# A change to a kernel

A Trainium2 kernel in raw Bass. Each change is traced through the code before it is run; then its result is given, and at the end why.

## The inputs

From the reference program:

~~~python
D_MODEL = 1024
BATCH = 1
SEQ = 1024
DEPTH = 1
RW_HEAD_DIM = 64
RW_WIDTH = D_MODEL // 2
RW_HEADS = RW_WIDTH // RW_HEAD_DIM
RW_DECAY_RANK = 64
RW_ICLR_RANK = 64
RW_GATE_RANK = 128
RW_GN_EPS = 64e-5
RET_QK_DIM = 64
RET_QK_WIDTH = D_MODEL // 2
RET_HEADS = RET_QK_WIDTH // RET_QK_DIM
RET_V_DIM = 2 * RET_QK_DIM
RET_V_WIDTH = RET_HEADS * RET_V_DIM
RET_CHUNK = 128
ROPE_BASE = 10000.0
RET_GN_EPS = 1e-5
D_FF = 2816
CONV_WIDTH = 3
RMS_EPS = 1e-6
RW_SIZES = (RW_WIDTH, RW_WIDTH, RW_WIDTH, RW_DECAY_RANK, RW_ICLR_RANK, RW_GATE_RANK)
RET_SIZES = (RET_QK_WIDTH, RET_QK_WIDTH, RET_V_WIDTH, RET_V_WIDTH)
RW_COLS = sum(RW_SIZES)
RET_COLS = sum(RET_SIZES)
IN_SIZES = (RW_COLS, RET_COLS, D_MODEL, D_MODEL)
IN_COLS = sum(IN_SIZES)
D_MIX = D_MODEL
D_POOL = D_MIX // 2
POOL_WINDOWS = (2, 4, 8, 16)
N_POOL_GROUPS = len(POOL_WINDOWS)
POOL_GROUP = D_POOL // N_POOL_GROUPS
HEAD_DIM = 64
D_ATTN = D_MIX - D_POOL
N_HEADS = D_ATTN // HEAD_DIM
N_KV_HEADS = 2
def setup_inputs(seed=0):
    out = dict(first_inputs(seed))
    for name, value in second_inputs(seed + 1).items():
        if name != "x":
            out[name + "_2"] = value
    return out
def setup_inputs(seed=0):
    import zlib
    import numpy as np
    out = dict(_drawn_inputs(seed))
    spreads = {}
    factors = {'rw_w2': 8.0, 'rw_lnx_b': 8.0, 'ffn_conv_b': 6.138, 'attn_sinks_2': 8.0}
    for name, (base, spread) in spreads.items():
        noise = np.random.default_rng([zlib.crc32(name.encode()), seed]).standard_normal(out[name].shape)
        drawn = base * np.exp(spread * noise) if base else spread * noise
        out[name] = jnp.asarray(drawn.astype(out[name].dtype))
    for name, factor in factors.items():
        out[name] = (out[name] * factor).astype(out[name].dtype)
    return out
~~~

## The kernel

This version passes the check below. Parts that the changes do not touch are left out, as marked.

~~~python
from contextlib import ExitStack
import numpy as np
import concourse.bass as bass
from concourse import mybir
F32 = mybir.dt.float32
F32R = mybir.dt.float32r
I32 = mybir.dt.int32
ALU = mybir.AluOpType
ACT = mybir.ActivationFunctionType
AX_X = mybir.AxisListType.X
P = 128
T = 1024
HALF = 512
D = 1024
KT = D // P
FF = 2816
FT = FF // P
PAIRS = 4
CH = 64
GROUPS = 4
LEVELS = 6
NB = T // P
# ... lines 23 to 39 left out
SPLIT_BEFORE = {"yrw": 0, "yret": 4, "merged": 12, "cat": 20}
M_ID, M_CENT, M_BLK, M_STRICT, M_INCL, M_LOW0T, M_LVL = 0, 1, 2, 3, 4, 5, 6
NMAT = M_LVL + LEVELS
M_CENT_RET = NMAT
LATER = 10
B_LORA, T_LORA = 0, 0
B_RW, T_RW = 2, 2
RW_B, RW_T = 4 + LATER, 6 + LATER
B_BRW, T_BRW = B_RW + RW_B * PAIRS, T_RW + RW_T * PAIRS
B_MRG, T_MRG = B_BRW + KT, T_BRW + KT
B_OUT, T_OUT = B_MRG + KT, T_MRG + KT
# ... lines 51 to 59 left out
def build(nc, xt, pos, w, par, mats, ret_tab, att_bias, pool_w, out):
    later_d = nc.dram_tensor("later_scratch", [48, P, T], F32).ap()
    yrw_d = nc.dram_tensor("yrw_scratch", [P, PAIRS, T], F32).ap()
    rot_d = nc.dram_tensor("rotary_scratch", [P // 4, 4, T], F32).ap()
    h_d = nc.dram_tensor("h_scratch", [P, KT, T], F32).ap()
    with ExitStack() as ctx:
        base = [((nc.sbuf_base + 31) // 32) * 32]
        def at(name, offset, shape, dt=F32):
            return nc.alloc_sbuf_tensor_at(name, shape, dt, offset=offset)
# ... lines 69 to 85 left out
        xhi = sb("xhi", [P, KT, T], F32R)
        xlo = sb("xlo", [P, KT, T], F32R)
        arena = base[0]
        assert arena + 28 * 4096 <= nc.sbuf_usable_end, (arena + 28 * 4096, nc.sbuf_usable_end)
        def tiles(name, i, shape, dt=F32):
            return at(name, arena + 4096 * i, shape, dt)
        def m(i):
            return mat[:, i, :]
# ... lines 94 to 98 left out
        psg = [ctx.enter_context(nc.psum_tensor(f"psg{b}", [P, T], F32)) for b in range(2)]
        psa = ctx.enter_context(nc.psum_tensor("psa", [P, 2, HALF], F32))
        psb = ctx.enter_context(nc.psum_tensor("psb", [P, 2, HALF], F32))
# ... lines 102 to 105 left out
        def sem(name):
            if name not in sems:
                sems[name] = ctx.enter_context(nc.semaphore(name))
            return sems[name]
# ... lines 110 to 112 left out
        g_full = sem("g_full")
        g_free = [sem("g_free0"), sem("g_free1")]
# ... lines 115 to 129 left out
        R, K, V, KK, SG, A, CS, E1, EN, G, BON = (
            tiles(f"rw_{n}", 8 + i, [P, T]) for i, n in enumerate("R K V KK SG A CS E1 EN G BON".split()))
# ... lines 132 to 135 left out
        VT = at("rw_VT", s_at, [P, 4, CH])
        Z = at("rw_Z", s_at + 1024, [P, 4, P])
        GH = at("rw_GH", s_at + 3072, [P, 4, P])
        XM = at("rw_XM", s_at + 5120, [P, 4, P], F32R)
        G0 = at("rw_G0", s_at + 7168, [P, 4, P], F32R)
        ZH = at("rw_ZH", s_at + 9216, [P, 4, P], F32R)
        e_at = arena + 15 * 4096
        RT = at("rw_RT", e_at, [P, 2, P])
        PT = at("rw_PT", e_at + 1024, [P, 2, P])
        ST = at("rw_ST", e_at + 2048, [P, 2, CH])
        YB = EN
        DG = R
        BE, KE = A, CS
# ... lines 149 to 167 stand in the diff
        oy = tiles("oy", 8, [P, 2, KT, HALF])
        osq = [tiles("osq0", 14, [P, 2, HALF]), tiles("osq1", 0, [P, 2, HALF])]
        osum = [tiles("osum0", 15, [P, 2, HALF]), tiles("osum1", 1, [P, 2, HALF])]
# ... lines 171 to 176 left out
        dy = at("dy", x_at, [P, KT, T])
        dh = at("dh", x_at + 32768, [P, KT, T])
# ... lines 179 to 200 left out
        def h_sum(h, j):
            return (psb[:, 0, :], psb[:, 1, :], psa[:, 1 - h, :])[j % 3]
        block = ctx.enter_context(nc.Block())
        @block.sync
        def _(sp):
            def stream(first, end, shift):
                with sp.Fori(first // 2, end // 2) as i:
                    for u in range(2):
# ... lines 209 to 215 stand in the diff
        @block.gpsimd
        def _(pool):
            pool.sem_inc(w_ready, 2)
            def split_block(i, u, width=D):
                pool.wait_ge(w_landed[u], 16 * i + 16)
                pool.wait_ge(w_used, 2 * i + u + 1)
                pool.sem_inc(go, 1)
# ... lines 223 to 230 left out
            def add_squares(name, sq, acc):
                pool.wait_ge(sem(name + "_sq"), 2)
                pool.tensor_tensor(acc[:, :], sq[:, 0, :], sq[:, 1, :], ALU.add).then_inc(sem(name + "_added"), 2)
                for j in range(2, KT):
                    pool.drain()
# ... lines 236 to 241 stand in the diff
                for u in range(2):
                    pool.wait_ge(sem("w_high"), 2 * i + u + 1)
                    pool.sem_inc(go, 1)
# ... lines 245 to 250 left out
            for j in BY_POOL:
                pool.wait_ge(sem("y_scaled"), j + 1)
                pool.tensor_tensor(y2[:, j, :], y2[:, j, :], h2[:, j, :], ALU.add).then_inc(sem("y_pool"), 1)
        @block.tensor
        def _(pe):
            pe.sem_inc(w_used, 1)
            def product(n, t, slot, b, use, rhs_hi, rhs_lo, kts=KT, col=0, first=True, other=None):
                pe.wait_ge(w_ready, n + 3)
                ps = other if other is not None else psg[b][:, :]
                if other is None:
                    pe.wait_ge(g_free[b], use + 1)
                for half in range(2):
                    cols = slice(half * HALF, (half + 1) * HALF)
                    for k in range(kts):
# ... lines 265 to 269 left out
                        pe.matmul(ps[:, cols], whi[:, slot, w_cols], rhs_lo(k, cols), start=False, stop=False)
                        mm = pe.matmul(ps[:, cols], wlo[:, slot, w_cols], rhs_hi(k, cols),
                                       start=False, stop=(k == kts - 1))
                mm.then_inc(g_full, 1)
            def x_h(k, cols):
                return xhi[:, k, cols]
            def x_l(k, cols):
                return xlo[:, k, cols]
            def sum_rows(ps, which, src):
                for half in range(2):
# ... lines 280 to 286 stand in the diff
                        w_cols = slice(k * P, (k + 1) * P)
                        mm = pe.matmul(psg[u][:, cols], whi[:, u, w_cols], xhi[:, k, cols], start=(k == 0), stop=False)
                        if begins and half == 0:
                            mm.then_inc(w_used, 1)
                        pe.matmul(psg[u][:, cols], whi[:, u, w_cols], xlo[:, k, cols], start=False, stop=False)
                        mm = pe.matmul(psg[u][:, cols], wlo[:, u, w_cols], xhi[:, k, cols],
                                       start=False, stop=(k == KT - 1))
                    if k == KT - 1:
                        mm.then_inc(g_full, 1)
                def ready(u):
                    pe.wait_ge(w_ready, b0 + u + 3)
# ... lines 298 to 303 stand in the diff
                    if j >= 0:
                        if j == 0:
                            ready(1)
                        feature(1, j)
                if not early:
                    ready(1)
                for k in range(early, KT):
                    if late and k == KT - 2:
                        pe.wait_ge(sem(late[0] + "_added"), KT)
                        token_sums(late[1]).then_inc(sem("norm_tot"), 1)
                    feature(1, k, begins=(k == early))
                if late:
                    pe.wait_ge(sem("norm_exp"), NORM[late[0]] + 1)
                    spread(late[2]).then_inc(sem("norm_rep"), 1)
# ... lines 318 to 356 left out
            with pe.Fori(0, PAIRS) as i:
                def later_products():
                    for f in range(LATER):
# ... lines 360 to 362 left out
                        slot, ps = f % 2, psg[j % 2]
# ... lines 364 to 386 left out
                for j in range(3, 6):
                    hi, lo = (ta_hi, ta_lo) if j < 5 else (sg_hi, sg_lo)
                    product(B_RW + RW_B * i + 3, T_RW + j, 1, j % 2, 8 * i + 1 + j // 2, lambda k, c, s=hi: s[:, c],
                            lambda k, c, s=lo: s[:, c], kts=1, col=(j - 3) * P, first=(j == 3),
                            other=flat(psb) if j == 4 else None)
# ... lines 392 to 402 left out
                for g in range(GROUPS):
# ... lines 404 to 407 left out
                    for tt in range(2):
                        tl = 2 * g + tt
                        for h in range(2):
                            rows = slice(h * CH, h * CH + CH)
# ... lines 412 to 430 left out
                    pe.wait_ge(sem("tr_act"), 8 * i + 2 * g + 2)
# ... lines 432 to 477 left out
                    pe.wait_ge(sem("gh_ready"), 4 * i + g + 1)
# ... lines 479 to 485 left out
                    for tt in range(2):
                        psy = bank[0] if tt == 0 else bank[3]
                        for h in range(2):
                            q, rows = 2 * tt + h, slice(h * CH, h * CH + CH)
                            pe.matmul(psy[rows, 0:P], GH[:, q, CH:P], SC[:, q, P:2 * P], start=True, stop=False)
                            pe.matmul(psy[rows, 0:P], VT[:, q, :], SC[:, q, 512:640], start=False, stop=False)
                        for c in range(2):
# ... lines 493 to 497 left out
                            for h in range(2):
                                q, rows = 2 * tt + h, slice(h * CH, h * CH + CH)
# ... lines 500 to 506 left out
                            for h in range(2):
                                rows = slice(h * CH, h * CH + CH)
# ... lines 509 to 511 left out
                            for h in range(2):
                                rows = slice(h * CH, h * CH + CH)
# ... lines 514 to 527 left out
            def branch_products():
                for j in range(KT):
                    pe.wait_ge(w_ready, B_BRW + j + 3)
                    if j:
                        pe.wait_ge(sem("br_free"), j)
                    else:
                        pe.wait_ge(g_free[0], T_BRW // 2 + 1)
                        pe.wait_ge(sem("op_split"), SPLIT_BEFORE["yrw"] + PAIRS)
                    for half in range(2):
                        cols = slice(half * HALF, (half + 1) * HALF)
                        for k in range(PAIRS):
# ... lines 539 to 544 left out
                            pe.matmul(psg[0][:, cols], whi[:, j % 2, w_cols], xlo[:, k, cols], start=False, stop=False)
                            yield
                            mm = pe.matmul(psg[0][:, cols], wlo[:, j % 2, w_cols], xhi[:, k, cols],
                                           start=False, stop=(k == PAIRS - 1))
                            if half == 1 and k == PAIRS - 1:
                                mm.then_inc(g_full, 1)
                            yield
            branch = branch_products()
            def fill_branch(k):
                for _ in range(k):
                    next(branch)
            psb_t = psb[:].rearrange("p a (b c) -> p (a b) c", c=P)
            psa_t = psa[:].rearrange("p a (b c) -> p (a b) c", c=P)
# ... lines 558 to 577 stand in the diff
                token_sums(RE[h]).then_inc(sem("rgn_sum"), 1)
            def ret_spread(p, h):
                pe.wait_ge(sem("rgn_exp"), 2 * p + h + 1)
                spread(RE[h]).then_inc(sem("rgn_rep"), 1)
            ret_values(0, 0)
# ... lines 583 to 590 stand in the diff
                                       RVT[:, h, c, :], start=True, stop=True)
                mm.then_inc(sem("kv_full"), 1)
                if p:
                    pe.wait_ge(sem("yret_done"), 2 * p)
                else:
                    pe.wait_ge(sem("rqd"), 1)
                for c in range(NB):
                    for h in range(2):
                        rows = slice(h * CH, h * CH + CH)
                        mm = pe.matmul((psa_t, psc_t)[h][:, c, :], q_k[rows, 1, c * P:c * P + P],
# ... lines 601 to 607 stand in the diff
                    pe.wait_ge(sem("rs_ready"), 2 * p + h + 1)
                    for c in range(NB):
                        pe.matmul(out_t[h][:, c, :], RVT[:, h, c, :], RP[h][:, c, :], start=(c % 4 == 0), stop=False)
# ... lines 611 to 617 stand in the diff
                fill_branch(12)
                ret_sums(p, 0)
                fill_branch(12)
                ret_spread(p, 0)
                fill_branch(12)
                if p + 1 < PAIRS:
                    ret_values(p + 1, 0)
                pe.wait_ge(sem("yret_done"), 2 * p + 1)
# ... lines 626 to 639 stand in the diff
            def out_ready(n):
                pe.wait_ge(w_ready, B_OUT + n + 3)
                pe.wait_ge(g_free[n % 2], T_OUT // 2 + 1 + max(0, n // 2 - 1))
            def out_block(n, ks=range(KT), begins=0):
                h = n // KT
                mm = half_block(out_dst(n), n % 2, ks, lambda k: mhi[:, h, k, :], lambda k: mlo[:, h, k, :], begins)
                if ks[-1] == KT - 1:
                    mm.then_inc(g_full, 1)
            out_ready(0)
            for k in range(KT):
                pe.wait_ge(sem("op_split"), SPLIT_BEFORE["merged"] + k + 1)
# ... lines 651 to 686 left out
            mm.then_inc(g_full, 1)
# ... lines 688 to 777 left out
            def scores(n):
# ... lines 779 to 783 left out
                for h in range(2):
                    rows = slice(h * CH, h * CH + CH)
# ... lines 786 to 820 left out
            streamed(B_O2, T_O2, sem("op_split"), SPLIT_BEFORE["cat"])
# ... lines 822 to 824 left out
        def _(v):
            tt, ts, stt = v.tensor_tensor, v.tensor_scalar, v.scalar_tensor_tensor
            MUL, ADD, SUB = ALU.mult, ALU.add, ALU.subtract
# ... lines 828 to 858 left out
            def split_low(name, src, hi, lo, n):
                for j in range(n):
                    v.wait_ge(sem("op_high"), SPLIT_BEFORE[name] + j + 1)
                    tt(lo[:, j, :], src[:, j, :], hi[:, j, :].bitcast(F32), SUB).then_inc(sem("op_split"), 1)
# ... lines 863 to 908 left out
            with v.Fori(0, PAIRS) as i:
# ... lines 910 to 956 left out
                for g in range(GROUPS):
# ... lines 958 to 964 left out
                    tt(SC[:, :, 0:P], SC[:, :, 0:P], many(M_ID, 4), ADD).then_inc(sem("at_unit"), 1)
                    for t2 in range(2):
                        v.wait_ge(sem("tr_full"), 8 * i + 2 * g + t2 + 1)
                        for c in range(2):
                            rows = slice(c * CH, c * CH + CH)
# ... lines 970 to 992 left out
                    stt(GH[:, :, :], bank[2].rearrange("p (q c) -> p q c", q=4), -1.0, G0[:, :, :].bitcast(F32),
                        MUL, SUB).then_inc(sem("gh_ready"), 1)
# ... lines 995 to 1006 left out
                tt(YB[:, :], YB[:, :], flat(psa), MUL).then_inc(sem("gn_nrm"), 1)
                v.wait_ge(sem("gn_aff"), i + 1)
                tt(YB[:, :], YB[:, :], BON[:, :], ADD)
                v.drain()
                tt(YB[:, :], YB[:, :], G[:, :], MUL).then_inc(sem("yrw_done"), 1)
            def by_token(t):
# ... lines 1013 to 1045 stand in the diff
                for c in range(1, NB - 1):
                    v.drain()
                    mm = stt(RS[:, c + 1, :], RS[:, c, :], par_col("cdecay", p), psn(psb)[:, c, :], MUL, ADD)
                mm.then_inc(sem("r_states"), 1)
# ... lines 1050 to 1061 stand in the diff
                    ts(sm[:, cols], psa[:, 0, 0:HALF:CH], 1.0 / P, 1e-5, MUL, ADD).then_inc(sem("rgn_ms"), 1)
                    v.wait_ge(sem("rgn_sd"), 2 * p + h + 1)
                    v.reciprocal(sm[:, cols], sm[:, cols])
                    v.drain()
                    v.tensor_copy(by_token(RE[h]), sm[:, cols].unsqueeze(2).broadcast_to([P, NB, P])
                                  ).then_inc(sem("rgn_exp"), 1)
                    v.wait_ge(sem("rgn_rep"), 2 * p + h + 1)
                    tt(RGS[:, h, :], RGS[:, h, :], flat(psa), MUL)
# ... lines 1070 to 1078 stand in the diff
                   ).then_inc(sem("op_split"), 1)
            def by_half(t):
                return t.rearrange("p (a c) -> p a c", a=2)
            v.sem_inc(sem("mg_done"), 2)
            for j in range(KT):
# ... lines 1084 to 1088 left out
                v.wait_ge(g_full, T_MRG + j + 1)
                tt(mgt[:, u, :], mgt[:, u, :], psg[u][:, :], MUL).then_inc(g_free[u], 1)
# ... lines 1091 to 1093 left out
            def residual(y, gain, x, h, next_gain, nth):
                for j in range(KT + 1):
# ... lines 1096 to 1099 left out
                    if j:
                        v.wait_ge(sem("norm_high"), KT * nth + j)
                        stt(xlo[:, j - 1, :], h[:, j - 1, :], par_col(next_gain, j - 1),
                            xhi[:, j - 1, :].bitcast(F32), MUL, SUB).then_inc(sem("norm_split"), 1)
            def half_cols(h):
                return slice(h * HALF, (h + 1) * HALF)
            def half_root(name, h):
# ... lines 1107 to 1111 left out
                v.tensor_copy(osum[h][:, 1, :].rearrange("p (n c) -> p n c", c=P),
                              sm[:, 0:4].unsqueeze(2).broadcast_to([P, 4, P])).then_inc(sem("norm_exp"), 1)
# ... lines 1114 to 1182 left out
            def second_halves(q):
                v.wait_ge(g_full, T_UP + q + 1)
                ps = (psa[:, 0, :], psb[:, 0, :], psb[:, 1, :], psa[:, 1, :])[q]
# ... lines 1186 to 1247 left out
            for g in range(4):
# ... lines 1249 to 1252 left out
                src, dst = pu, ps2
                for k in range(g + 1):
# ... lines 1255 to 1258 left out
                    src, dst = dst, (ps4 if dst is ps2 else ps2)
# ... lines 1260 to 1348 left out
        def _(s):
            act = s.activation
            SIG, SQ, CP, IDN, SQRT, EXP = ACT.Sigmoid, ACT.Square, ACT.Copy, ACT.Identity, ACT.Sqrt, ACT.Exp
# ... lines 1352 to 1363 left out
            def high(name, src, hi, n):
                for j in range(n):
                    act(hi[:, j, :], src[:, j, :], CP).then_inc(sem("op_high"), 1)
# ... lines 1367 to 1397 left out
                            ).then_inc(sem("rot_stored"), 16)
            for b in range(2):
                s.sem_inc(sem(f"stored{b}"), 16)
            s.sem_inc(sem("yrw_stored"), 16)
            s.wait_ge(sem("rot_stored"), 64)
            with s.Fori(0, PAIRS) as i:
# ... lines 1404 to 1423 left out
                act(G[:, :], psg[1][:, :], CP).then_inc(g_free[1], 1)
# ... lines 1425 to 1429 left out
                s.wait_ge(sem("yrw_stored"), 16 * i + 16)
# ... lines 1431 to 1433 left out
                for g in range(GROUPS):
                    s.wait_ge(sem("at_unit"), 4 * i + g + 1)
                    act(ATH[:, :, :], SC[:, :, 0:P], CP).then_inc(sem("at_hi"), 1)
                    for t2 in range(2):
                        s.wait_ge(sem("tr_dve"), 8 * i + 2 * g + t2 + 1)
                        act(VT[:, 2 * t2:2 * t2 + 2, :], bank[t2][:, 256:384].rearrange("p (h d) -> p h d", h=2), CP)
                        act(Z[:, 2 * t2:2 * t2 + 2, 0:CH], bank[t2][:, 384:512].rearrange("p (h d) -> p h d", h=2), CP
                            ).then_inc(sem("tr_act"), 1)
# ... lines 1442 to 1445 left out
                    act(ZH[:, :, :], Z[:, :, :], CP).then_inc(sem("z_ready"), 1)
                    for lv in range(1, LEVELS - 1):
                        s.wait_ge(sem("m_full"), 16 * i + 4 * g + lv)
                        act(M[:, :, :], bank[3].rearrange("p (q c) -> p q c", q=4), CP).then_inc(sem("m_act"), 1)
# ... lines 1450 to 1452 left out
                    act(G0[:, :, :], bank[3].rearrange("p (q c) -> p q c", q=4), CP).then_inc(sem("g0_ready"), 1)
                    for t2 in range(2):
                        tl = 2 * g + t2
                        for c in range(2):
                            step = 4 * g + 2 * t2 + c
                            s.wait_ge(sem("s_full"), 16 * i + step + 1)
                            act(ST[:, (step + 1) % 2, :], bank[1 + c][:, 0:CH], CP).then_inc(sem("s_new"), 1)
                        s.wait_ge(sem("y_full"), 8 * i + tl + 1)
                        act(YB[:, tl * P:tl * P + P], (bank[0] if t2 == 0 else bank[3])[:, 0:P], CP
# ... lines 1462 to 1464 left out
                act(TM[:, :], YB[:, :], SQ).then_inc(sem("hd_sq"), 1)
# ... lines 1466 to 1468 left out
                act(YB[:, :], YB[:, :], IDN, scale=pp[:, 8:9], bias=pp[:, 9:10]).then_inc(sem("gn_aff"), 1)
                put_later(9)
# ... lines 1471 to 1495 stand in the diff
            def gate_sigmoid(p):
# ... lines 1497 to 1503 stand in the diff
                s.wait_ge(g_full, T_BRW + j + 1)
# ... lines 1505 to 1532 stand in the diff
                s.wait_ge(sem("ro_full"), 2 * p + 2)
# ... lines 1534 to 1555 stand in the diff
                s.wait_ge(sem("mg_done"), j + 3)
                act(mhi[:, :, j, :], merged[:, :, j, :], CP).then_inc(sem("op_high"), 1)
            for j in range(KT):
                u = j % 2
                s.wait_ge(sem("mg_done"), j + 1)
                for buf, row in ((mgr, S_GRW), (mgt, S_GRET), (mbr, S_BRW)):
                    s.dma_start(buf[:, u, :], later_d[row + j]).then_inc(sem(f"mg_in{u}"), 16)
                s.wait_ge(sem(f"mg_in{u}"), 48 * (j // 2) + 48)
                act(mgr[:, u, :], mgr[:, u, :], SIG)
                act(mgt[:, u, :], mgt[:, u, :], SIG).then_inc(sem("mg_sig"), 1)
# ... lines 1566 to 1569 left out
            def evacuate(t0, name, y, sq):
                with s.Fori(0, KT // 2) as i:
                    for u in range(2):
                        s.wait_ge(sem(name + "_added"), 2 * i + u + 1)
                        s.wait_ge(g_full, t0 + 2 * i + u + 1)
                        s.sem_inc(go, 1)
                        act(sq[:, u, :], psg[u][:, :], SQ).then_inc(sem("tile_sq"), 1)
                        act(y[:, bass.ds(2 * i + u, 1), :].rearrange("p a t -> p (a t)"), psg[u][:, :], CP
                            ).then_inc(g_free[u], 1)
            def evacuate_half(n):
                h, j = n // KT, n % KT
                src = psg[n % 2][:, (n // 2 % 2) * HALF:(n // 2 % 2 + 1) * HALF]
                s.wait_ge(g_full, T_OUT + n + 1)
                if j > 1:
                    s.wait_ge(sem("out_added"), n - 1)
                act(osq[h][:, j % 2, :], src, SQ).then_inc(sem("tile_sq"), 1)
                act(oy[:, h, j, :], src, CP).then_inc(g_free[n % 2], 1)
# ... lines 1587 to 1740 left out
                s.dma_start(out[:, j, :], y2[:, j, :]).then_inc(sem("stored"), 16)
            s.wait_ge(sem("stored"), 16 * KT)
def constants():
    i = np.arange(P)
    t, s = i[:, None], i[None, :]
    mats = np.zeros((NMAT + 1, P, P), np.float32)
    mats[M_ID] = np.eye(P)
    same = (t // CH) == (s // CH)
    mats[M_CENT] = np.eye(P) - same / CH
    mats[M_CENT_RET] = np.eye(P) - 1 / P
    mats[M_BLK] = same
    mats[M_STRICT] = same & (t < s)
    mats[M_INCL] = same & (t <= s)
# ... lines 1754 to 1761 left out
    for p in range(PAIRS):
        for h in range(2):
# ... lines 1764 to 1766 left out
            rows = slice(h * CH, h * CH + CH)
# ... lines 1768 to 1790 left out
def kernel(**inputs):
# ... lines 1792 to 1794 left out
    mats, ret, bias, tab = constants()
# ... lines 1796 to 1855 left out
    for name, a in given.items():
        a = np.ascontiguousarray(a)
        arrays[name] = a
        args.append(nc.dram_tensor(name, a.shape, mybir.dt.from_np(a.dtype), kind="ExternalInput").ap())
    args.append(nc.dram_tensor("out", (P, KT, T), F32, kind="ExternalOutput").ap())
# ... lines 1861 to 1863 left out
~~~

## The check

Each version is built for the chip and then run in the instruction-level simulator with its race detector on. The run must end, and the outputs must be finite and agree with the reference within bounds. A version can fail by a data race, a semaphore race, a deadlock, NaN or inf, wrong values, a read of memory that it has not written, or a refusal by the build. The simulator fills memory that was never written with NaN and refuses most reads of bytes that still belong to an earlier tile.

## Change 1, to the kernel above

~~~diff
--- before.py
+++ after.py
@@ -149,19 +149,22 @@
         def spare(name, i, shape, dt=F32):
             return at(name, x_at + (4096 * (4 + i) if i < 4 else 32768 + 4096 * i), shape, dt)
         yret = tiles("yret", 0, [P, KT, T])
-        yrw = tiles("yrw", 4, [P, PAIRS, T])
-        rott = tiles("rott", 8, [P, 2, T])
-        rstage = tiles("rstage", 10, [P, 2, T])
-        RV, RG = tiles("RV", 12, [P, 2, T]), tiles("RG", 14, [P, 2, T])
-        RQD, RKD = tiles("RQD", 16, [P, T]), tiles("RKD", 17, [P, T])
+        yrw = [tiles("yrw0", 9, [P, T]), tiles("yrw1", 2, [P, T]), tiles("yrw2", 3, [P, T]), YB]
+        rott = tiles("rott", 10, [P, 2, T])
+        rstage = tiles("rstage", 8, [P, 2, T])
+        RV, RG = tiles("RV", 12, [P, 2, T]), [spare("RG0", 0, [P, 2, T]), tiles("RG", 14, [P, 2, T])]
+        RQD = [tiles("RQD0", 6, [P, T]), tiles("RQD", 16, [P, T])]
+        RKD = [tiles("RKD0", 7, [P, T]), tiles("RKD", 17, [P, T])]
         RGS = tiles("RGS", 20, [P, 2, T])
         RVT = tiles("RVT", 22, [P, 2, NB, P])
         RKT, RS = tiles("RKT", 24, [P, NB, P]), tiles("RS", 25, [P, NB, P])
-        RP, RC = [tiles("RP0", 26, [P, NB, P]), spare("RP1", 6, [P, NB, P])], tiles("RC", 27, [P, P])
-        rraw = [spare("rraw0", 0, [P, 2, T]), tiles("rraw1", 18, [P, 2, T])]
-        rswp = spare("rswp", 2, [P, 2, T])
+        RP, RC = [tiles("RP0", 26, [P, NB, P]), spare("RP1", 6, [P, NB, P])], at("RC", arena + 27 * 4096 + 3072, [P, P])
+        rraw = [tiles("rraw_first", 4, [P, 2, T]), tiles("rraw1", 18, [P, 2, T]), spare("rraw0", 0, [P, 2, T])]
+        rraw.append(rraw[1])
+        rswp = [tiles("rswp_first", 6, [P, 2, T]), spare("rswp", 2, [P, 2, T])]
         RE = [spare("RE0", 4, [P, T]), spare("RE1", 7, [P, T])]
-        RTAB = spare("RTAB", 5, [P, 2, 4, P])
+        RTABS = spare("RTAB", 5, [P, 2, 4, P])
+        RTAB = [tiles("RTAB_first", 14, [P, 4, P])] + [RTABS[:, p % 2, :, :] for p in range(1, PAIRS)]
         mgr, mgt, mbr = tiles("mgr", 24, [P, 2, T]), tiles("mgt", 26, [P, 2, T]), tiles("mbr", 8, [P, 2, T])
         merged, mlo = tiles("merged", 0, [P, 2, KT, HALF]), tiles("mlo", 0, [P, 2, KT, HALF], F32R)
         mhi = tiles("mhi", 16, [P, 2, KT, HALF], F32R)
@@ -209,7 +212,61 @@
                         sp.wait_ge(w_ready, 2 * i + u + 1)
                         sp.dma_start(wraw[:, u, :], w[bass.ds(2 * i + u - shift, 1)].rearrange("n p c -> p (n c)")
                                      ).then_inc(w_landed[u], 16)
-            stream(0, B_OUT + KT, 0)
+            def first_rows(part, landed):
+                rows = later_d[part:part + 1]
+                sp.dma_start(rraw[0][:, part:part + 1, :], rows.rearrange("a p t -> p a t")).then_inc(landed, 16)
+                for q in range(4):
+                    dst, src = q * 32, (q ^ 1) * 32
+                    sp.dma_start(rswp[0][dst:dst + 32, part:part + 1, :],
+                                 rows[:, src:src + 32, :].rearrange("a p t -> p a t")).then_inc(landed, 16)
+            def load_pair(p):
+                sp.dma_start(RTAB[p], ret_tab[p]).then_inc(sem("ret_in"), 16)
+                rows = later_d[6 * p:6 * p + 2]
+                sp.dma_start(rraw[p][:, :, :], rows.rearrange("a p t -> p a t")).then_inc(sem("ret_in"), 16)
+                for q in range(4):
+                    dst, src = q * 32, (q ^ 1) * 32
+                    sp.dma_start(rswp[1][dst:dst + 32, :, :], rows[:, src:src + 32, :].rearrange("a p t -> p a t")
+                                 ).then_inc(sem("ret_in"), 16)
+                load_values(p)
+            def load_values(p):
+                sp.dma_start(RV[:, :, :], later_d[6 * p + 2:6 * p + 4].rearrange("a p t -> p a t")
+                             ).then_inc(sem("rv_in"), 16)
+            def load_gates(p):
+                sp.dma_start(RG[min(p, 1)][:, :, :], later_d[6 * p + 4:6 * p + 6].rearrange("a p t -> p a t")
+                             ).then_inc(sem("rg_in"), 16)
+            stream(0, B_BRW, 0)
+            for b in range(2):
+                sp.wait_ge(sem(f"stored{b}"), 80 + 16)
+            sp.wait_ge(sem("rot_stored"), 64)
+            sp.wait_ge(sem("tr_act"), 8 * PAIRS)
+            sp.dma_start(RTAB[0][:, :, :], ret_tab[0]).then_inc(sem("ret_in"), 16)
+            first_rows(1, sem("ret_in"))
+            for r in range(4):
+                sp.dma_start(rott[r * 32:r * 32 + 32, :, :], rot_d[:, 2 * (r % 2):2 * (r % 2) + 2, :]
+                             ).then_inc(sem("rot_in"), 16)
+            sp.dma_start(RC[:, :], mats[:, M_CENT_RET, :]).then_inc(sem("rv_in"), 16)
+            load_values(0)
+            first_rows(0, sem("rq_in"))
+            sp.wait_ge(sem("yrw_stored"), 16 * PAIRS)
+            sp.wait_ge(sem("gh_ready"), GROUPS * PAIRS)
+            for r in range(PAIRS - 1):
+                sp.dma_start(yrw[r][:, :], yrw_d[:, r, :]).then_inc(sem("yrw_in"), 16)
+            stream(B_BRW, B_BRW + 2, 0)
+            sp.wait_ge(g_full, T_BRW)
+            load_gates(0)
+            sp.wait_ge(sem("yrw_done"), PAIRS)
+            sp.wait_ge(sem("rv_tr"), 2)
+            load_pair(1)
+            for p in range(1, PAIRS):
+                stream(B_BRW + 2 * p, B_BRW + 2 * p + 2, 0)
+                sp.wait_ge(sem("rg_done"), p)
+                load_gates(p)
+                if p + 1 < PAIRS:
+                    sp.wait_ge(sem("rkd"), p + 1)
+                    sp.wait_ge(sem("rs_ready"), 2 * p)
+                    sp.wait_ge(sem("rv_tr"), 2 * p + 2)
+                    load_pair(p + 1)
+            stream(B_MRG, B_OUT + KT, 0)
             stream(B_OUT + KT, B_UP + AGAIN, KT)
             stream(B_UP + AGAIN, B_DOWN + FT, KT + AGAIN)
             stream(B_DOWN + FT, NBLK, KT + AGAIN + FT)
@@ -236,6 +293,16 @@
                     pool.wait_ge(sem(name + "_sq"), j + 1)
                     pool.tensor_tensor(acc[:, :], acc[:, :], sq[:, j, :], ALU.add).then_inc(sem(name + "_added"), 1)
             split_blocks(0, B_BRW)
+            pool.wait_ge(sem("ret_in"), 96)
+            pool.wait_ge(sem("rot_in"), 64)
+            key, other = rraw[0][:, 1, :], rswp[0][:, 1, :]
+            pool.tensor_tensor(key, key, rott[:, 1, :], ALU.mult)
+            pool.tensor_tensor(other, other, rott[:, 0, :], ALU.mult)
+            pool.drain()
+            pool.tensor_tensor(key, key, other, ALU.add)
+            pool.drain()
+            pool.tensor_tensor(RKD[0][:, :].rearrange("p (n c) -> p n c", c=P), key.rearrange("p (n c) -> p n c", c=P),
+                               RTAB[0][:, 3:4, :].broadcast_to([P, NB, P]), ALU.mult).then_inc(sem("rkd"), 1)
             split_blocks(B_BRW, B_MRG, PAIRS * P)
             split_blocks(B_MRG, B_DOWN)
             with pool.Fori(0, FT) as i:
@@ -280,7 +347,7 @@
                     mm = pe.matmul(ps[:, half, :], m(which), src[:, half * HALF:(half + 1) * HALF],
                                    start=True, stop=True)
                 return mm
-            def streamed(b0, t0, split, before, early=0, late=None):
+            def streamed(b0, t0, split, before, early=0, late=None, between=None):
                 def feature(u, k, begins=False):
                     for half in range(2):
                         cols = slice(half * HALF, (half + 1) * HALF)
@@ -298,6 +365,8 @@
                     pe.wait_ge(g_free[u], t0 // 2 + 1)
                 ready(0)
                 for k in range(KT):
+                    if between and k == 2:
+                        between()
                     pe.wait_ge(split, before + k + 1)
                     feature(0, k, begins=(k == 0))
                     j = k - (KT - early)
@@ -558,20 +627,24 @@
             psc_t = psg[1][:].rearrange("p (b c) -> p b c", c=P)
             out_t = [psb_t, psc_t]
             def ret_values(p, h):
-                if h == 0:
+                dst = psb_t
+                if p == 0 and h == 1:
+                    pe.wait_ge(g_free[1], 8 * PAIRS + 2)
+                    dst = psc_t
+                elif h == 0:
                     pe.wait_ge(sem("rv_in"), 16 * p + 32)
                     if p:
                         pe.wait_ge(sem("yret_done"), 2 * p - 1)
                 else:
                     pe.wait_ge(sem("rv_tm"), 2 * p + 1)
                 for c in range(NB):
-                    mm = pe.matmul(psb_t[:, c, :], RV[:, h, c * P:c * P + P], RC[:, :], start=True, stop=True)
+                    mm = pe.matmul(dst[:, c, :], RV[:, h, c * P:c * P + P], RC[:, :], start=True, stop=True)
                 mm.then_inc(sem("rv_tr"), 1)
             def ret_keys(p):
-                pe.wait_ge(sem("rv_tm"), 2 * p + 2)
+                pe.wait_ge(sem("rv_tm"), 2 * p + 2 if p else 1)
                 pe.wait_ge(sem("rkd"), p + 1)
                 for c in range(NB):
-                    mm = pe.transpose(psb_t[:, c, :], RKD[:, c * P:c * P + P], m(M_ID))
+                    mm = pe.transpose(psb_t[:, c, :], RKD[min(p, 1)][:, c * P:c * P + P], m(M_ID))
                 mm.then_inc(sem("rk_tr"), 1)
             def ret_sums(p, h):
                 pe.wait_ge(sem("rgn_sq"), 2 * p + h + 1)
@@ -583,8 +656,11 @@
             ret_values(0, 1)
             ret_keys(0)
             for p in range(PAIRS):
-                q_k = rraw[p % 2]
+                q_k = rraw[p]
+                if p:
+                    fill_branch(6)
                 pe.wait_ge(sem("rk_tm"), p + 1)
+                pe.wait_ge(sem("rv_tm"), 2 * p + 2)
                 for c in range(NB):
                     for h in range(2):
                         mm = pe.matmul(psb_t[h * CH:h * CH + CH, c, :], RKT[:, c, h * CH:h * CH + CH],
@@ -601,7 +677,7 @@
                                        q_k[rows, 0, c * P:c * P + P], start=True, stop=True)
                         if c == NB - 1:
                             mm.then_inc(sem("rs_full"), 1)
-                fill_branch(12)
+                fill_branch(6 if p else 12)
                 pe.wait_ge(sem("r_states"), p + 1)
                 pe.wait_ge(sem("rqd"), p + 1)
                 for h in range(2):
@@ -611,7 +687,7 @@
                 for c in range(1, NB):
                     for h in range(2):
                         rows = slice(h * CH, h * CH + CH)
-                        mm = pe.matmul(out_t[h][:, c, :], RS[rows, c, :], RQD[rows, c * P:c * P + P],
+                        mm = pe.matmul(out_t[h][:, c, :], RS[rows, c, :], RQD[min(p, 1)][rows, c * P:c * P + P],
                                        start=False, stop=(c % 4 == 3))
                         if c == NB - 1:
                             mm.then_inc(sem("ro_full"), 1)
@@ -626,14 +702,14 @@
                 ret_sums(p, 1)
                 if p + 1 < PAIRS:
                     ret_values(p + 1, 1)
-                ret_spread(p, 1)
                 if p + 1 < PAIRS:
+                    ret_spread(p, 1)
                     ret_keys(p + 1)
             def plain(b0, t0, pairs, first=0):
                 with pe.Fori(first, pairs) as i:
                     for u in range(2):
                         product(b0 + 2 * i + u, t0 + u, u, u, t0 // 2 + i, x_h, x_l)
-            streamed(B_MRG, T_MRG, sem("op_split"), SPLIT_BEFORE["yret"])
+            streamed(B_MRG, T_MRG, sem("op_split"), SPLIT_BEFORE["yret"], between=lambda: ret_spread(PAIRS - 1, 1))
             plain(B_MRG, T_MRG, KT // 2, 1)
             def out_dst(n):
                 return psg[n % 2][:, (n // 2 % 2) * HALF:(n // 2 % 2 + 1) * HALF]
@@ -1013,33 +1089,39 @@
                 return t[:, :].rearrange("p (n c) -> p n c", c=P)
             def psn(ps):
                 return ps[:].rearrange("p a (b c) -> p (a b) c", c=P)
-            def rotate(p):
-                q_k = rraw[p % 2]
-                if p == 0:
-                    v.wait_ge(sem("rot_in"), 64)
-                for n, (lo, hi) in enumerate(((1, 2), (0, 1)) if p == 0 else ((0, 2),)):
-                    if n == 0:
-                        v.wait_ge(sem("ret_in"), 96 * p + 96)
-                    else:
-                        v.wait_ge(sem("rq_in"), 80)
-                    tt(q_k[:, lo:hi, :], q_k[:, lo:hi, :], rott[:, 1:2, :].broadcast_to([P, hi - lo, T]), MUL)
-                    tt(rswp[:, lo:hi, :], rswp[:, lo:hi, :], rott[:, 0:1, :].broadcast_to([P, hi - lo, T]), MUL)
-                    v.drain()
-                    tt(q_k[:, lo:hi, :], q_k[:, lo:hi, :], rswp[:, lo:hi, :], ADD)
-                    if n == 0:
-                        v.drain()
-                        tt(by_token(RKD), q_k[:, 1, :].rearrange("p (n c) -> p n c", c=P),
-                           RTAB[:, p % 2, 3:4, :].broadcast_to([P, NB, P]), MUL).then_inc(sem("rkd"), 1)
-                    else:
-                        v.drain()
+            def turned(p, n):
+                return rott[:, n:n + 1, :].broadcast_to([P, 2, T])
+            def rotate_products(p):
+                v.wait_ge(sem("ret_in"), 96 * p + 96)
+                tt(rraw[p][:, :, :], rraw[p][:, :, :], turned(p, 1), MUL)
+                tt(rswp[1][:, :, :], rswp[1][:, :, :], turned(p, 0), MUL)
+            def rotate_sum(p):
+                v.drain()
+                tt(rraw[p][:, :, :], rraw[p][:, :, :], rswp[1][:, :, :], ADD)
+                v.drain()
+                tt(by_token(RKD[1]), rraw[p][:, 1, :].rearrange("p (n c) -> p n c", c=P),
+                   RTAB[p][:, 3:4, :].broadcast_to([P, NB, P]), MUL).then_inc(sem("rkd"), 1)
             def decay_queries(p):
-                tt(by_token(RQD), rraw[p % 2][:, 0, :].rearrange("p (n c) -> p n c", c=P),
-                   RTAB[:, p % 2, 2:3, :].broadcast_to([P, NB, P]), MUL).then_inc(sem("rqd"), 1)
+                tt(by_token(RQD[min(p, 1)]), rraw[p][:, 0, :].rearrange("p (n c) -> p n c", c=P),
+                   RTAB[p][:, 2:3, :].broadcast_to([P, NB, P]), MUL).then_inc(sem("rqd"), 1)
+            def operand_low(name, src, j):
+                v.wait_ge(sem("op_high"), SPLIT_BEFORE[name] + j + 1)
+                tt(xlo[:, j, :], src, xhi[:, j, :].bitcast(F32), SUB).then_inc(sem("op_split"), 1)
             v.memset(id2[:, :], 1.0)
-            rotate(0)
-            v.wait_ge(sem("yrw_stored"), 16 * PAIRS + 16)
+            v.wait_ge(sem("rot_in"), 64)
+            v.wait_ge(sem("ret_in"), 96)
+            v.wait_ge(sem("rq_in"), 80)
+            query, other = rraw[0][:, 0, :], rswp[0][:, 0, :]
+            tt(query, query, rott[:, 1, :], MUL)
+            tt(other, other, rott[:, 0, :], MUL)
+            v.drain()
+            tt(query, query, other, ADD)
+            v.drain()
             decay_queries(0)
-            split_low("yrw", yrw, xhi, xlo, PAIRS)
+            for j in range(PAIRS):
+                operand_low("yrw", yrw[j][:, :], j)
+            for b in range(2):
+                v.wait_ge(sem(f"stored{b}"), 80 * PAIRS + 16)
             for p in range(PAIRS):
                 v.wait_ge(sem("kv_full"), p + 1)
                 v.tensor_copy(RS[:, 1, :], psn(psb)[:, 0, :])
@@ -1050,12 +1132,12 @@
                 for h in range(2):
                     v.wait_ge(sem("rs_full"), 2 * p + h + 1)
                     ps = psn(psa) if h == 0 else psg[1][:, :].rearrange("p (b c) -> p b c", c=P)
-                    tt(RP[h][:, :, :], ps, RTAB[:, p % 2, h:h + 1, :].broadcast_to([P, NB, P]), MUL
+                    tt(RP[h][:, :, :], ps, RTAB[p][:, h:h + 1, :].broadcast_to([P, NB, P]), MUL
                        ).then_inc(sem("rs_ready"), 1)
                 v.wait_ge(sem("rg_sig"), p + 1)
-                tt(RGS[:, :, :], RGS[:, :, :], RG[:, :, :], MUL).then_inc(sem("rg_done"), 1)
+                tt(RGS[:, :, :], RGS[:, :, :], RG[min(p, 1)][:, :, :], MUL).then_inc(sem("rg_done"), 1)
                 if p + 1 < PAIRS:
-                    rotate(p + 1)
+                    rotate_products(p + 1)
                 for h in range(2):
                     cols = slice(NB * h, NB * h + NB)
                     v.wait_ge(sem("rgn_sum"), 2 * p + h + 1)
@@ -1070,9 +1152,17 @@
                     v.drain()
                     tt(yret[:, 2 * p + h, :], flat(psb) if h == 0 else psg[1][:, :], RGS[:, h, :], MUL
                        ).then_inc(sem("yret_done"), 1)
+                    if h == 0 and p + 1 < PAIRS:
+                        rotate_sum(p + 1)
+                    elif h == 0:
+                        for j in range(2):
+                            operand_low("yret", yret[:, j, :], j)
+                if p == 0:
+                    v.wait_ge(sem("yrw_stored"), 16 * PAIRS + 16)
                 if p + 1 < PAIRS:
                     decay_queries(p + 1)
-            split_low("yret", yret, xhi, xlo, KT)
+            for j in range(2, KT):
+                operand_low("yret", yret[:, j, :], j)
             def merged_low(j):
                 v.wait_ge(sem("op_high"), SPLIT_BEFORE["merged"] + j + 1)
                 tt(mlo[:, :, j, :], merged[:, :, j, :], mhi[:, :, j, :].bitcast(F32), SUB
@@ -1471,25 +1561,12 @@
                 s.wait_ge(sem("yrw_done"), i + 1)
                 s.dma_start(yrw_d[:, bass.ds(i, 1), :].rearrange("p a t -> p (a t)"), YB[:, :]
                             ).then_inc(sem("yrw_stored"), 16)
-            def load_queries_keys(p):
-                s.dma_start(RTAB[:, p % 2, :, :], ret_tab[p]).then_inc(sem("ret_in"), 16)
-                for parts in ((slice(1, 2), slice(0, 1)) if p == 0 else (slice(0, 2),)):
-                    landed = sem("rq_in") if parts == slice(0, 1) else sem("ret_in")
-                    rows = later_d[6 * p:6 * p + 2][parts]
-                    s.dma_start(rraw[p % 2][:, parts, :], rows.rearrange("a p t -> p a t")).then_inc(landed, 16)
-                    for q in range(4):
-                        dst, src = q * 32, (q ^ 1) * 32
-                        s.dma_start(rswp[dst:dst + 32, parts, :], rows[:, src:src + 32, :].rearrange("a p t -> p a t")
-                                    ).then_inc(landed, 16)
-            def load_values(p):
-                s.dma_start(RV[:, :, :], later_d[6 * p + 2:6 * p + 4].rearrange("a p t -> p a t")
-                            ).then_inc(sem("rv_in"), 16)
-            def load_gates(p):
-                s.dma_start(RG[:, :, :], later_d[6 * p + 4:6 * p + 6].rearrange("a p t -> p a t")
-                            ).then_inc(sem("rg_in"), 16)
             def values(p, h):
                 s.wait_ge(sem("rv_tr"), 2 * p + h + 1)
-                act(RVT[:, h, :, :], psb[:].rearrange("p a (b c) -> p (a b) c", c=P), CP).then_inc(sem("rv_tm"), 1)
+                ps = psb[:].rearrange("p a (b c) -> p (a b) c", c=P)
+                if p == 0 and h == 1:
+                    ps = psg[1][:, :].rearrange("p (b c) -> p b c", c=P)
+                act(RVT[:, h, :, :], ps, CP).then_inc(sem("rv_tm"), 1)
             def keys(p):
                 s.wait_ge(sem("rk_tr"), p + 1)
                 act(RKT[:, :, :], psb[:].rearrange("p a (b c) -> p (a b) c", c=P), CP).then_inc(sem("rk_tm"), 1)
@@ -1497,7 +1574,7 @@
                 if p:
                     s.wait_ge(sem("yret_done"), 2 * p)
                 s.wait_ge(sem("rg_in"), 16 * p + 16)
-                act(RGS[:, :, :], RG[:, :, :], SIG).then_inc(sem("rg_sig"), 1)
+                act(RGS[:, :, :], RG[min(p, 1)][:, :, :], SIG).then_inc(sem("rg_sig"), 1)
             def put_branch(j):
                 if j > 1:
                     s.wait_ge(sem(f"stored{j % 2}"), 80 * PAIRS + 16 + 16 * (j // 2))
@@ -1505,28 +1582,16 @@
                 act(rstage[:, j % 2, :], psg[0][:, :], CP).then_inc(sem("br_free"), 1)
                 s.wait_ge(sem("br_free"), j + 1)
                 s.dma_start(later_d[S_BRW + j], rstage[:, j % 2, :]).then_inc(sem(f"stored{j % 2}"), 16)
-            s.dma_start(RC[:, :], mats[:, M_CENT_RET, :]).then_inc(sem("rv_in"), 16)
-            load_values(0)
-            for r in range(4):
-                s.dma_start(rott[r * 32:r * 32 + 32, :, :], rot_d[:, 2 * (r % 2):2 * (r % 2) + 2, :]
-                            ).then_inc(sem("rot_in"), 16)
-            load_queries_keys(0)
-            s.wait_ge(sem("yrw_stored"), 16 * PAIRS + 16)
-            s.dma_start(yrw[:, :, :], yrw_d).then_inc(sem("yrw_in"), 16)
-            for b in range(2):
-                s.wait_ge(sem(f"stored{b}"), 80 * PAIRS + 16)
-            load_gates(0)
+            def operand_high(src, j):
+                act(xhi[:, j, :], src, CP).then_inc(sem("op_high"), 1)
             for h in range(2):
                 values(0, h)
             keys(0)
-            s.wait_ge(sem("yrw_in"), 16)
-            high("yrw", yrw, xhi, PAIRS)
+            s.wait_ge(sem("yrw_in"), 16 * (PAIRS - 1))
+            for j in range(PAIRS):
+                operand_high(yrw[j][:, :], j)
             gate_sigmoid(0)
             for p in range(PAIRS):
-                if p + 1 < PAIRS:
-                    s.wait_ge(sem("rkd") if p else sem("rqd"), p + 1)
-                    load_queries_keys(p + 1)
-                    load_values(p + 1)
                 s.wait_ge(sem("ro_full"), 2 * p + 1)
                 act(RE[0][:, :], flat(psb), SQ).then_inc(sem("rgn_sq"), 1)
                 put_branch(2 * p)
@@ -1534,22 +1599,25 @@
                 act(RE[1][:, :], psg[1][:, :], SQ).then_inc(sem("rgn_sq"), 1)
                 s.wait_ge(sem("rgn_ms"), 2 * p + 1)
                 act(sm[:, 0:NB], sm[:, 0:NB], SQRT).then_inc(sem("rgn_sd"), 1)
-                if p + 1 < PAIRS:
-                    s.wait_ge(sem("rg_done"), p + 1)
-                    load_gates(p + 1)
                 put_branch(2 * p + 1)
                 if p + 1 < PAIRS:
                     values(p + 1, 0)
+                else:
+                    s.sem_inc(g_free[0], PAIRS)
+                    operand_high(yret[:, 0, :], 0)
+                    operand_high(yret[:, 1, :], 1)
                 s.wait_ge(sem("rgn_ms"), 2 * p + 2)
                 act(sm[:, NB:2 * NB], sm[:, NB:2 * NB], SQRT).then_inc(sem("rgn_sd"), 1)
                 if p + 1 < PAIRS:
                     values(p + 1, 1)
                     keys(p + 1)
                     gate_sigmoid(p + 1)
-            for b in range(2):
-                s.sem_inc(g_free[b], PAIRS)
+            s.wait_ge(sem("yret_done"), KT - 1)
+            for j in range(2, KT - 1):
+                operand_high(yret[:, j, :], j)
             s.wait_ge(sem("yret_done"), KT)
-            high("yret", yret, xhi, KT)
+            s.sem_inc(g_free[1], PAIRS)
+            operand_high(yret[:, KT - 1, :], KT - 1)
             for b in range(2):
                 s.wait_ge(sem(f"stored{b}"), 80 * PAIRS + 16 + 16 * PAIRS)
             def merged_high(j):
~~~

### Trace

1. The hunks, in order.
- Tiles: `yrw` becomes tiles 9, 2, 3 and YB (16). `rott` is at 10-11 and `rstage` at 8-9. `RG[0]` is spare 0-1, `RQD[0]`/`RKD[0]` are tiles 6/7, and `RC` is tile 27 + 3072. `rraw` is 4-5, 18-19, spare 0-1, 18-19. `rswp` is 6-7 or spare 2-3. `RTAB[0]` is in tile 14.
- sync: all retention loads move here, on ret_in, rq_in, rot_in, rv_in, rg_in, yrw_in; the weight stream is cut into pieces.
- gpsimd: rotates the first key and increments rkd.
- tensor: `between` in `streamed`; `ret_values(0, 1)` goes to psg[1]; fills are split 6/6; the last `ret_spread` moves into the merge product.
- vector: rotation is split in two, and the low halves are done per tile.
- scalar: loads are removed, high halves are done per tile, and g_free increments move.

2. Spare geometry. Spare 0-3 are xhi rows 4-7 and spare 4-7 are xlo rows 4-7, if `x_at` is the start of xhi (that line is left out). `load_gates(0)` writes spare 0-1 after `sp.wait_ge(g_full, T_BRW)`. T_BRW = 2 + 16*4 = 66, so every product reading xhi is complete. That line closes it.

3. Aliases inside the first pair. `RKD[0]` (tile 7) covers `rswp[0][:, 1]`. The pool reads `other`, drains, adds, drains, then writes RKD[0]. `RQD[0]` (tile 6) covers `rswp[0][:, 0]` with the same two drains on vector. Both are in order. `RTAB[0]` in tile 14 lies under `RG[1]`; `load_gates(1)` waits for rg_done 1, which vector issues after both RTAB[0] score multiplies of pair 0.

4. yrw. Rows 0-2 load after `yrw_stored` 64 = 16 initial + 3 stores. The fourth is YB in place. YB is also `RQD[1]`, whose first write is `decay_queries(1)`, after `yrw_stored` 80 and after operand_low(3). rstage[1] is yrw[0]; branch product 0 needs op_split 4, so that tile is already consumed.

5. Later pairs. `load_pair(2)` writes spare 0-1 (RG[0], freed at rg_done 1), and rswp[1] is freed by rkd 2. `load_pair(3)` writes tiles 18-19; its `rs_ready` 4 follows the pair 1 score matmuls and the reads of RTAB[1]. RV is guarded by rv_tr 2p+2. Rows up to 23 of later_d were produced by RW pairs 0-2 if rows run ten per pair. The reuse waits in put_later are left out.

6. Weight stream: can it deadlock? At p=1, blocks 60 and 61 need w_ready 61 and 62, so block 59 must be split, which needs w_used 60, i.e. block 58 begun. Branch 0 begins in pair 0's first fill, which needs block 58 split and the yrw halves. At p=2, block 61 needs block 60 begun, in the first 6-step fill of pair 1. At p=3, block 62 begins in pair 2. Each load needed earlier (pair and gate) is issued ahead of the blocking stream. Fills are 48 per pair, 192 in all, and 8*2*4*3 = 192. No cycle.

7. Tail. At p=3 scalar increments g_free[0] by 4 after put_branch(7); T_MRG//2+1 = 38 = 34+4. xhi rows 0-1 are rewritten after g_full T_BRW+8, so the branch products are done. The spread at k==2 needs rgn_exp 8. Vector reaches it after operand_low 0 and 1, whose highs are issued before scalar waits rgn_ms 8. psg[1] is only reached by `ready(1)`, after yret_done 8. This works.

8. PSUM in pair 0. ret_values(0, 1) writes psg[1] after g_free[1] 34; scores reuse psg[1] only after `rv_tm` 2. ret_keys(0) overwrites psb after rv_tm 1. ret_values(0, 0) now waits on an early rv_in, so its order against group-norm readers of psb rests on lines left out.

9. Counts of ret_in. The first group is RTAB 16 + row 16 + four swaps 64 = 96. Pool waits `ret_in` 96 and vector waits `ret_in` 96. The second group, `load_pair(1)`, adds another 96 to the same semaphore. Can it be issued before the first group has landed, or before those waits pass?

10. The waits of sync between the two groups are yrw_stored 64, gh_ready 16, w_ready 59 and 60 inside `stream(B_BRW, B_BRW + 2, 0)`, g_full 66, yrw_done 4 and rv_tr 2.
- w_ready 60 means block 57 is split, which pool does before its `pool.wait_ge(sem("ret_in"), 96)`.
- yrw_done 4 is issued by vector before its own ret_in wait.
- rv_tr 2 comes from ret_values(0, 0) and (0, 1), which wait for rv_in 32 and g_free[1] 34. Neither needs ret_in; the first tensor wait that does is rkd 1 in ret_keys(0), after rv_tr 2.
- gh_ready, yrw_stored and g_full belong to the earlier phase.

So nothing carries "ret_in reached 96" or "pool and vector passed 96" back to sync.

11. Does queue order cover it? rv_in's DMAs are issued after those of ret_in on the same queue. "DMA: Bandwidth & Descriptors" in the Trainium skill says completion is not FIFO per issuing engine. It also warns that two DMAs in flight sharing one semaphore let early engine completions of the second satisfy a wait meant for the first. Its strongly ordered increments may save the silicon case where every DMA uses all 16 engines, but no semaphore edge says so. The removed scalar code issued pair 1's loads after `rqd` 1, which followed vector's ret_in wait; that wait went with the block and nothing replaced it.

12. Compare the others. load_pair(2) waits rkd 2, which follows vector's wait for 192. rv_in's second group follows rv_tr 2. rg_in's follows rg_done. rq_in, rot_in and yrw_in have one group each. Only load_pair(1) lacks the edge.

13. Weighing. Data placement, space, PSUM and progress hold on the printed lines. The one fault is ret_in: the waits for 96 in pool and vector can be met by increments of pair 1's loads. On ordinary timing values would be right, so the race detector is expected to report it first, as a semaphore race. The remaining doubt is whether same-queue DMAs count as ordered.

Verdict before the run: it fails with a semaphore race (chance of passing: 40 in 100).

### Result

The version passed the check.

## Why change 1 passed

A near version failed with a data race:

~~~text
RaceCondition: Single-core race (core 0)
WRITE(yret_102) without proper synchronization with prior op READ(stage_70) that updates stored0 to 336, but this WRITE only waited on stored0 >= 320. The prior op is SDMA packets on HWDGE queue of Activation (qActDynamicHW) engines 0,1,2,3,4,5,6,7,8,9,10,11,12,13,14,15 (#52 on engine 0).
[cut]
~~~

From that version to this one:

~~~diff
--- before.py
+++ after.py
@@ -1121,4 +1121,6 @@
             for j in range(PAIRS):
                 operand_low("yrw", yrw[j][:, :], j)
+            for b in range(2):
+                v.wait_ge(sem(f"stored{b}"), 80 * PAIRS + 16)
             for p in range(PAIRS):
                 v.wait_ge(sem("kv_full"), p + 1)
~~~

The easiest place to break was the last stores out of the staging buffers, whose bytes `yret` reuses. In the old kernel scalar waited `stored{b}` to `80 * PAIRS + 16` = 336 before `load_gates(0)`. That load raised `rg_in`, then `gate_sigmoid` raised `rg_sig`, and vector waits `rg_sig` before it writes `yret`.

The change moves `load_gates(0)` to sync, whose own wait is only `80 + 16` = 96, the ten stores of the first pair. So the chain no longer carries 336. The new vector loop `v.wait_ge(sem(f"stored{b}"), 80 * PAIRS + 16)` before the pair loop restores it.

Without those two lines the message names the pair: WRITE(`yret_102`) against READ(`stage_70`), which takes `stored0` to 336 while the write had waited only for 320, one DMA short. The rule, from the message and the DMA page, is that on the DMA's own semaphore only the full count shows that it has finished with its bytes.

The `ret_in` reuse also holds. `load_pair(1)` follows `rv_tr` 2, which follows `rv_in` 32. The DMA page says a semaphore increment lands only after every earlier write from its SDMA engine. By that page's rule for k, these 128- and 32-partition loads should use all 16 engines, so `ret_in` has reached 96 by then. That the checker reasons this way is likely; it printed nothing.

On a chip. No chip run of this version is shown, and a pass in the simulator leaves that open.

The trace in hindsight. Step 10 went wrong: "nothing carries 'ret_in reached 96'". It followed `rv_tr` 2 back to `rv_in` 32 and stopped, without asking what `rv_in` 32 implies. `load_values(0)` is issued after `first_rows(1, sem("ret_in"))` on the same queue, and step 11 itself cited strongly ordered increments, then dismissed them as no semaphore edge. Counting partitions of each load would have shown 16 engines for all of them. Pool and vector need not have passed their waits first, since 96 was already made up of the first group alone. Step 12's "Only load_pair(1) lacks the edge" falls with it, and step 13's ranking too.

No step visited the real risk. The removed scalar wait for `80 * PAIRS + 16` and its replacement on vector are both printed. Step 11 looked for waits lost with the removed block but named only `rqd`, and step 5 took the finished stores of later pairs as given by row order, though sync waits only for 96.

To carry over. When loads move to another engine, list every wait removed with them and find which engine now carries each full count to the writers of the reused bytes. Before calling a shared DMA semaphore racy, check whether a completion wait on a later DMA on the same queue, over all the same SDMA engines, already implies the earlier increments.
